# A change to a kernel

A Trainium2 kernel in raw Bass. Each change is traced through the code before it is run; then its result is given, and at the end why.

## The inputs

From the reference program:

~~~python
D_MODEL = 1024
BATCH = 1
SEQ = 512
DEPTH = 2
DEC_BATCH = 8
DEC_SEQ = 8
PAST_LEN = 2048
PAGE_SIZE = 128
N_META = 16
MLA_HEADS = 8
MLA_Q_RANK = 256
MLA_KV_RANK = 128
MLA_NOPE = 64
MLA_ROPE = 32
MLA_V = 64
MLA_SCALE = (MLA_NOPE + MLA_ROPE) ** -0.5
ROPE_THETA = 10000.0
Q_BLOCK = 128
GLA_HEADS = 4
GLA_DK = 32
GLA_DV = 64
GLA_GATE_RANK = 16
GLA_TAU = 16.0
ML_HEADS = 4
ML_DH = 64
ML_WIDTH = ML_HEADS * ML_DH
CONV_W = 4
CHUNK = 64
MIX_WIDTH = MLA_HEADS * MLA_V + GLA_HEADS * GLA_DV + ML_WIDTH
N_EXPERTS = 16
N_GROUPS = 4
E_PER_GROUP = N_EXPERTS // N_GROUPS
TOP_K = 2
D_EXPERT = 256
ALPHA = (2 * DEPTH) ** 0.25
BETA = (8 * DEPTH) ** -0.25
LN_EPS = 1e-5
RMS_EPS = 1e-6
IN_SIZES = (MLA_Q_RANK, MLA_KV_RANK, MLA_ROPE,
            GLA_HEADS * GLA_DK, GLA_HEADS * GLA_DK, GLA_HEADS * GLA_DV, GLA_GATE_RANK, GLA_HEADS * GLA_DV,
            ML_WIDTH, ML_WIDTH, ML_HEADS, ML_HEADS, ML_WIDTH)
D_IN = sum(IN_SIZES)
~~~

The reference program's inputs, by name, type and shape:

~~~text
x_prompt: float32 [1, 512, 1024]
x_sample: float32 [8, 8, 1024]
cache_kv_latent: float32 [2, 160, 128, 128]
cache_k_rope: float32 [2, 160, 128, 32]
state_gla: float32 [2, 8, 4, 32, 64]
state_mlstm_C: float32 [2, 8, 4, 64, 64]
state_mlstm_n: float32 [2, 8, 4, 64]
state_mlstm_m: float32 [2, 8, 4]
state_mlstm_conv: float32 [2, 8, 3, 256]
page_table: int32 [8, 16]
meta_tokens: float32 [16, 1024]
ln_in_g: float32 [1024]
ln_in_b: float32 [1024]
w_in: float32 [2, 1024, 1976]
mla_q_norm: float32 [2, 256]
mla_w_uq: float32 [2, 256, 768]
mla_kv_norm: float32 [2, 128]
mla_w_ukv: float32 [2, 128, 1024]
gla_w_a: float32 [2, 16, 128]
gla_b_a: float32 [2, 128]
gla_norm: float32 [2, 64]
ml_conv_w: float32 [2, 4, 256]
ml_conv_b: float32 [2, 256]
ml_w_q: float32 [2, 4, 64, 64]
ml_w_k: float32 [2, 4, 64, 64]
ml_b_i: float32 [2, 4]
ml_b_f: float32 [2, 4]
ml_norm: float32 [2, 256]
ml_skip: float32 [2, 256]
w_out: float32 [2, 1024, 1024]
ln1_g: float32 [2, 1024]
ln1_b: float32 [2, 1024]
ln2_g: float32 [2, 1024]
ln2_b: float32 [2, 1024]
router_w: float32 [1024, 16]
router_bias: float32 [16]
moe_w_gate: float32 [2, 16, 1024, 256]
moe_w_up: float32 [2, 16, 1024, 256]
moe_w_down: float32 [2, 16, 256, 1024]
~~~

## The kernel

This version passes the check below. Parts that the changes do not touch are left out, as marked.

~~~python
from contextlib import ExitStack
import numpy as np
import concourse.bass as bass
from concourse import mybir
F32 = mybir.dt.float32
I32 = mybir.dt.int32
BF16 = mybir.dt.bfloat16
ALU = mybir.AluOpType
ACT = mybir.ActivationFunctionType
AX = mybir.AxisListType
P = 128
D = 1024
KD = D // P
DEPTH = 2
N_META, SEQ = 16, 512
TP = N_META + SEQ
NSEQ, TS = 8, 8
T = TP + NSEQ * TS
HALF = T // 2
TT = -(-T // P)
LAST = T - (TT - 1) * P
H = 8
LAT, ROPE, NOPE, MV = 128, 32, 64, 64
PAST, PAGE = 2048, 128
NPAGES = PAST // PAGE
POOL = NSEQ * NPAGES * 5 // 4
KEYS_ROW = 16
ROWS_PAGE = PAGE // KEYS_ROW
SCALE = float((NOPE + ROPE) ** -0.5)
GK, GV, GH = 32, 64, 4
GR = 16
TAU = 16.0
MH, DH = 4, 64
CONV = 4
C = 66
NCH = TP // C
NS = NSEQ * TS
E = 16
F = 256
ALPHA = float((2 * DEPTH) ** 0.25)
LN_EPS, RMS_EPS = 1e-5, 1e-6
NEG = -1.0e30
QT = 16
QB = [(0, QT)] + [(QT + P * i, QT + P * (i + 1)) for i in range(4)]
UNITS = [(j, i) for j in range(4) for i in (4, 3, 2, 1)] + [(0, 0)]
NU = len(UNITS)
NOVER = 2 * T // P
NTILE = E + NOVER
SH = [slice(0, HALF), slice(HALF, T)]
COL = dict(cq=0, ckv=256, kr=384, gq=416, gk=544, gv=672, ga=928, gr=944, mu=1200, mv=1456, mi=1712, mo=1720)
CHUNKS = [("mu", 0), ("mu", 1), ("gq", 0), ("gk", 0), ("gv", 0), ("gv", 1), ("mv", 0), ("mv", 1),
          ("gr", 0), ("gr", 1), ("mo", 0), ("mo", 1), ("cq", 0), ("cq", 1), ("ckv", 0)]
EARLY = 8
NTAIL = (CONV - 1) * (1 + NSEQ)
NSLOT = 4
PARTS = [slice(0, 3 * P), slice(3 * P, T)]
TILES = [(0, 1, 2), (3, 4)]
SMALL = 104
VEC = [("q_norm", 2), ("kv_norm", 1), ("b_a", 1), ("gla_norm", 1), ("conv_w", 8), ("conv_b", 2), ("ml_norm", 2),
# ... lines 60 to 66 left out
NVEC = _n + 2 * KD
VW = dict(VEC)
def shape_constants():
# ... lines 70 to 72 left out
    def put(name, a):
        nonlocal n
        a = np.asarray(a, f).reshape(a.shape[0], -1)
        full = np.zeros((P, a.shape[1]), f)
        full[:a.shape[0]] = a
        at[name] = (n, a.shape[1])
        n += a.shape[1]
        out.append(full)
# ... lines 81 to 98 left out
    put("before", p[:, None] < p[None, :])
    put("token", p[:, None] + P * np.arange(TT)[None, :])
    put("expert_slot", np.repeat(P * np.arange(E)[None, :], P, 0))
    put("over_slot", np.repeat((E - 1) * P - P * np.arange(E)[None, :], P, 0))
    put("iota", np.repeat(np.arange(P)[None, :], P, 0))
    k4 = np.arange(4)
    put("earlier4", np.repeat((k4[None, :, None] > k4[None, None, :]), P, 0))
# ... lines 106 to 116 left out
    pos = np.concatenate([np.arange(TP), np.tile(PAST + np.arange(TS), NSEQ)]).astype(f)
    ang = (pos[None, :] * inv[:, None]).astype(f)
    put("cos", np.tile(np.cos(ang), (8, 1)))
    put("sin", np.tile(np.concatenate([-np.sin(ang), np.sin(ang)], 0), (4, 1)))
    return np.concatenate(out, 1).astype(f), at
def build(nc, I, O, at, ncols):
    with ExitStack() as ctx:
        def sb(name, shape, dt=F32):
            return ctx.enter_context(nc.sbuf_tensor(name, shape, dt))[tuple(slice(None) for _ in shape)]
        sems = {}
        def S(name):
            if name not in sems:
                sems[name] = ctx.enter_context(nc.semaphore(name))
            return sems[name]
        const = sb("const", [P, ncols])
        def cst(name, rows=P):
            a, w = at[name]
            return const[0:rows, a:a + w]
# ... lines 135 to 151 left out
        OVN = 28900
        over = sb("over", [P, OVN])
        ps = ctx.enter_context(nc.psum_tensor("ps", [P, 8, 512], F32))
        def col(name, l, k=0):
            r = VROW[name] + (l * VW[name] if name in VW else 0) + k
            return vec[:, r:r + 1]
        class Area:
            def __init__(self, start):
                self.n = start
            def get(self, *dims):
                w = int(np.prod(dims))
                v = over[:, self.n:self.n + w]
                self.n += w
                assert self.n <= OVN, self.n
                if len(dims) == 2:
                    v = v.rearrange("p (a b) -> p a b", b=dims[1])
                elif len(dims) == 3:
                    v = v.rearrange("p (a b c) -> p a b c", b=dims[1], c=dims[2])
                elif len(dims) == 4:
                    v = v.rearrange("p (a b c d) -> p a b c d", b=dims[1], c=dims[2], d=dims[3])
                return v
        zflat = zT.rearrange("p a b -> p (a b)")
        mflat = mix.rearrange("p a b -> p (a b)")
        def tok(t, rows=P, cols=slice(0, D)):
            v = zflat[0:rows, t * D:(t + 1) * D] if t < 4 else mflat[0:rows, 0:D]
            return v[:, cols]
        def rows_of(t):
            return P if t < TT - 1 else LAST
# ... lines 180 to 241 left out
        NPB = 3
# ... lines 243 to 284 left out
        prod, below = lists.get(2, TT, E), lists.get(E, TT - 1)
        row12, pairs = lists.get(2, TT), lists.get(TT, 4, 6)
        beaten = lists.get(TT, 4, 4)
        assert lists.n <= moe.n - 2 * D
        hot = xgT.rearrange("p a k n -> p (a k n)")[:, 0:2 * TT * P].rearrange("p (x t n) -> p x t n", x=2, t=TT)
        yg = over[:, 0:2 * TT * D].rearrange("p (a b) -> p a b", b=D)
        assert 2 * TT * D <= 2 * KD * 2 * F + 2 * 2 * D
# ... lines 292 to 313 left out
        x_rows = nc.dram_tensor("x_rows", [T, D], F32, kind="Internal").ap()
        y_rows = nc.dram_tensor("y_rows", [NTILE * P, D], F32, kind="Internal").ap()
        def projection(j):
            name, part = CHUNKS[j]
            return dict(cq=cq, gv=gv, gr=gr, mv=mv, mo=mo)[name][:, part, :] if name not in ("ckv", "gq", "gk") \
                else dict(ckv=ckv, gq=gq, gk=gk)[name]
        def late_halves(c):
            n = 2 * (len(CHUNKS) - EARLY)
            two = n - (NCH + 1)
            first = 2 * c if c < two else two + c
            return [(x, EARLY + (first + x) // 2, (first + x) % 2) for x in range(2 if c < two else 1)]
        plan = []
        index = {}
        def nth(g):
            return sum(1 for c in plan[:g + 1] if c == plan[g])
        rel_sem = {"A": S("released_by_scalar"), "D": S("released_by_vector")}
        filled = S("bank_filled")
        def full(eng, key):
            eng.wait_ge(filled, index[key] + 1)
        def bank(key):
            return ps[:, index[key] % 8, :]
        def rel(ins, key, who):
            assert plan[index[key]] == who, key
            ins.then_inc(rel_sem[who], 1)
        barriers = {}
        def barrier(eng, name):
            barriers[name] = barriers.get(name, 0) + 1
            eng.drain().then_inc(S("stage_ended"), 1)
            eng.wait_ge(S("stage_ended"), 5 * barriers[name])
        def fetches(l, e):
            return l * len(range(e % 3, E, 3)) + e // 3 + 1
        wlast = {}
        def wseq(l, what, j):
            return l * (len(CHUNKS) + NSLOT) + (j if what == "in" else len(CHUNKS) + j)
        block_ = ctx.enter_context(nc.Block())
        @block_.tensor
        def _(pe):
            mm = nc.tensor.matmul
            waited = {}
            def wait(name, v):
                pe.wait_ge(S(name), v)
            def released(g):
                c = plan[g]
                v = nth(g)
                if waited.get(c, 0) < v:
                    waited[c] = v
                    pe.wait_ge(rel_sem[c], v)
            def group(key, consumer):
                g = len(plan)
                plan.append(consumer)
                index[key] = g
                if g >= 8:
                    released(g - 8)
                return ps[:, g % 8, :]
            def drained(key):
                released(index[key])
            def done(ins):
                ins.then_inc(filled, 1)
            def tr(out, in_, n):
                return nc.tensor.transpose(out, in_, ident[0:n, 0:n])
# ... lines 374 to 377 left out
            def to_features(n):
                wait("rows_normed", n + 1)
                wait("odd_rows_normed", n + 1)
                for k in range(KD):
                    for x in range(2):
                        b = group(("xin", n, k, x), "DA"[k % 2])
                        for t in ((0, 1, 2, 3), (4,))[x]:
                            q = rows_of(t)
                            i = tr(b[:, (t % 4) * P:(t % 4) * P + q], tok(t, q, slice(k * P, (k + 1) * P)), q)
                        done(i)
            to_features(0)
            for l in range(DEPTH):
                barrier(pe, "pe")
                def project(j, h):
                    u = wseq(l, "in", j)
                    wait(f"wslot{u % NSLOT}", 16 * (u // NSLOT + 1))
                    b = group(("in", l, j, h), "DA"[h] if CHUNKS[j][0] != "mu" else "A")
                    for k in range(KD):
                        i = mm(b[:, 0:HALF], wslot[:, u % NSLOT, k, :], xT[:, k, SH[h]], start=(k == 0), stop=(k == KD - 1))
                    done(i)
                    wlast[u] = ("in", l, j, 1)
# ... lines 399 to 576 left out
                def query(m):
                    for h in range(2):
                        b = group(("q", l, m, h), ("AD"[h] if m < 4 else "A" if m < 6 else "D"))
                        for k in range(2):
                            i = mm(b[:, 0:HALF], wuq[:, k, m * P:(m + 1) * P], cq[:, k, SH[h]], start=(k == 0), stop=(k == 1))
                        done(i)
# ... lines 583 to 704 left out
                def queries(buf, rows, sq_):
                    return buf[rows, sq_, :, :].rearrange("p h t -> p (h t)")
# ... lines 707 to 728 left out
                def probs_turned(p_):
                    wait("ps_exp", l * (NSEQ // 2) + p_ + 1)
                    for q in range(4):
                        b = group(("psT", l, p_, q), "DA"[q % 2])
                        for k in range(4):
                            i = tr(b[:, k * P:(k + 1) * P], psm[:, (4 * q + k) * P:(4 * q + k + 1) * P], P)
                        done(i)
                    b = group(("psT", l, p_, 4), "D")
                    done(tr(b[0:QT, 0:P], psm[:, PAST:PAST + QT], P))
# ... lines 738 to 751 left out
                def latents_turned(p_):
                    wait("so_scaled", l * (NSEQ // 2) + p_ + 1)
                    b = group(("oT", l, p_), "A")
                    done(tr(b[:, 0:P], osb, P))
# ... lines 756 to 787 left out
                    for k in range(KD):
                        i = mm(b[:, 0:w], weights[:, k, :], mix[:, k, PARTS[part]], start=(k == 0), stop=(k == KD - 1))
                    done(i)
                def sums_turned(t):
                    part = 0 if t < 3 else 1
                    o, q = (t - 3 * part) * P, rows_of(t)
                    drained(("out", l, part, KD - 1))
                    for x in range(2):
                        b = group(("zr", l, t, x), "DA"[x])
                        for k in range(4):
                            i = tr(b[0:q, k * P:(k + 1) * P], zs[part][:, 4 * x + k, o:o + q], P)
                        done(i)
                def features_turned(part):
                    wait("low_normed", TT * l + TILES[part][-1] + 1)
                    wait("high_normed", TT * l + TILES[part][-1] + 1)
                    for k in range(KD):
                        b = group(("xf", l, part, k), "DA"[k % 2])
                        for a, t in enumerate(TILES[part]):
                            q = rows_of(t)
                            i = tr(b[:, a * P:a * P + q], rn[0:q, t, k * P:(k + 1) * P], q)
                        done(i)
                def routed(part):
                    drained(("xf", l, part, KD - 2))
                    drained(("xf", l, part, KD - 1))
                    b = group(("route", l, part), "A")
                    for a, t in enumerate(TILES[part]):
                        r = rows_of(t)
                        for k in range(KD):
                            i = mm(b[0:r, a * E:(a + 1) * E], xT[:, k, t * P:t * P + r], routerw[:, k, :], start=(k == 0), stop=(k == KD - 1))
                    done(i)
                def rows_turned(t):
                    q = rows_of(t)
                    drained(("xf", l, t // 3, KD - 2))
                    drained(("xf", l, t // 3, KD - 1))
                    for x in range(2):
                        b = group(("xt", l, t, x), "A")
                        for k in range(4):
                            i = tr(b[0:q, k * P:(k + 1) * P], xT[:, 4 * x + k, t * P:t * P + q], P)
                        done(i)
                for m in range(KD):
                    out_projection(0, m)
                for t in range(3):
                    out_projection(1, t)
                    sums_turned(t)
                for m in range(3, 6):
                    out_projection(1, m)
                features_turned(0)
                out_projection(1, 6)
                for t in range(3):
                    rows_turned(t)
                out_projection(1, 7)
                sums_turned(3)
                sums_turned(4)
                routed(0)
                features_turned(1)
                routed(1)
                rows_turned(3)
                rows_turned(4)
                wait("onehots", l + 1)
                b = group(("rank", l), "D")
                mm(b[:, 0:4 * E], cst("before"), r4[:, 0:4, :], start=True, stop=False)
                mm(b[:, 4 * E:TT * E], cst("before")[0:LAST, :], r4[0:LAST, 4, :], start=False, stop=False)
                mm(b[:, TT * E:(TT + 1) * E], ones, r4[:, 0, :], start=False, stop=False)
                mm(b[:, E:TT * E], ones, r4[:, 0:1, :].to_broadcast([P, 4, E]), start=False, stop=False)
                for t in range(1, 4):
                    mm(b[:, (t + 1) * E:(TT + 1) * E], ones, r4[:, t:t + 1, :].to_broadcast([P, TT - t, E]), start=False, stop=False)
                done(mm(b[:, TT * E:(TT + 1) * E], ones[0:LAST, :], r4[0:LAST, 4, :], start=False, stop=True))
                wait("rows_hot", l + 1)
                b = group(("tokens", l), "D")
                for t in range(TT):
                    r = rows_of(t)
                    for x in range(2):
                        i = mm(b[:, 0:NTILE], hot[0:r, x, t, :], in_tile[0:r, x, t, :], start=(t + x == 0), stop=(t == TT - 1 and x == 1))
                done(i)
                def turn(e):
                    wait(f"x_fetched{e % 3}", 16 * fetches(l, e))
                    for x in range(2):
                        b = group(("xg", l, e, x), "A")
                        for k in range(4):
                            i = tr(b[:, k * P:(k + 1) * P], xg[:, e % 3, (4 * x + k) * P:(4 * x + k + 1) * P], P)
                        done(i)
                def up(e):
                    wait(f"wgu{e % 2}", 32 * ((l * E + e) // 2 + 1))
                    for x in range(2):
                        drained(("xg", l, e, x))
                    b = group(("up", l, e), "D")
                    for k in range(KD):
                        i = mm(b, xgT[:, e % 2, k, :], wgu[:, e % 2, k, :], start=(k == 0), stop=(k == KD - 1))
                    done(i)
                def turn_h(e):
                    wait("h_done", l * E + e + 1)
                    b = group(("hT", l, e), "D")
                    for f in range(2):
                        i = tr(b[:, f * P:(f + 1) * P], hh[:, e % 2, f * P:(f + 1) * P], P)
                    done(i)
                def down(e):
                    wait(f"wdn{e % 2}", 16 * ((l * E + e) // 2 + 1))
                    drained(("hT", l, e))
                    for x in range(2):
                        b = group(("dn", l, e, x), "A")
                        for f in range(2):
                            i = mm(b, hT[:, e % 2, f, :], wdn[:, e % 2, f, x * 512:(x + 1) * 512], start=(f == 0), stop=(f == 1))
                        done(i)
                turn(0)
                for e in range(E + 1):
                    if e >= 1:
                        turn_h(e - 1)
                    if e < E:
                        up(e)
                    if e + 1 < E:
                        turn(e + 1)
                    if e >= 1:
                        down(e - 1)
                barrier(pe, "pe")
                def overflow(k, count):
                    with pe.If(count > k):
                        pe.wait_ge(S(f"over_fetched_{l}"), 16 * (k + 1))
                        for c in range(KD):
                            i = tr(ps[:, c // 4, (c % 4) * P:(c % 4 + 1) * P], xg[:, 1, c * P:(c + 1) * P], P)
                        i.then_inc(S(f"over_x_turned_{l}"), 1)
                        pe.wait_ge(S(f"over_x_copied_{l}"), k + 1)
                        pe.wait_ge(S(f"over_weights_{l}"), 48 * (k + 1))
                        for c in range(KD):
                            i = mm(ps[:, 2, :], xgT[:, 0, c, :], wgu[:, 0, c, :], start=(c == 0), stop=(c == KD - 1))
                        i.then_inc(S(f"over_up_{l}"), 1)
                        pe.wait_ge(S(f"over_h_{l}"), k + 1)
                        for f in range(2):
                            i = tr(ps[:, 3, f * P:(f + 1) * P], hh[:, 0, f * P:(f + 1) * P], P)
                        i.then_inc(S(f"over_h_turned_{l}"), 1)
                        pe.wait_ge(S(f"over_h_copied_{l}"), k + 1)
                        for x in range(2):
                            for f in range(2):
                                i = mm(ps[:, 4 + x, :], hT[:, 0, f, :], wdn[:, 0, f, x * 512:(x + 1) * 512], start=(f == 0), stop=(f == 1))
                        i.then_inc(S(f"over_down_{l}"), 1)
                        if k + 1 < NOVER:
                            overflow(k + 1, count)
                overflow(0, pe.value_load(dyn[0:1, NOVER:NOVER + 1], min_val=0, max_val=NOVER))
# ... lines 925 to 928 left out
        def drained_by_other(eng, key):
            eng.wait_ge(rel_sem[plan[index[key]]], nth(index[key]))
        @block_.scalar
        def _(act):
            f_ = nc.scalar.activation
            def sig(ins, name, k=1):
                ins.then_inc(S(name), k)
            def log_of(key, out, scale, eps):
                full(act, key)
                rel(f_(out, bank(key)[:, 0:HALF], ACT.Ln, bias=eps, scale=scale), key, "A")
            def copy(key, dst, src, scale=None):
                full(act, key)
                if scale is None:
                    rel(f_(dst, src, ACT.Copy), key, "A")
                else:
                    rel(f_(dst, src, ACT.Copy, scale=scale), key, "A")
            copy("vec", vec[:, :], bank("vec")[:, 0:P])
            act.drain().then_inc(S("vec_ready"), 1)
            def root_of_rows(n, rows=True):
                act.wait_ge(S("rows_var"), n + 1)
                f_(rstd, bnag[:, :, 1], ACT.Ln, bias=cst("epsln"))
                act.drain()
                sig(f_(rstd, rstd, ACT.Exp, scale=-0.5), "rows_root")
                if not rows:
                    return
                act.wait_ge(S("rows_shift"), n + 1)
                for t in range(1, TT, 2):
                    q = rows_of(t)
                    f_(tok(t, q), tok(t, q), ACT.Identity, bias=shift[0:q, t:t + 1], scale=rstd[0:q, t:t + 1])
                act.drain().then_inc(S("odd_rows_normed"), 1)
            def to_features(n, g, b, l):
                for k in range(1, KD, 2):
                    for x in range(2):
                        key = ("xin", n, k, x)
                        full(act, key)
                        q = slice(0, 512) if x == 0 else slice(512, T)
                        rel(f_(xT[:, k, q], bank(key)[:, 0:q.stop - q.start], ACT.Identity, bias=col(b, l, k), scale=col(g, l, k)), key, "A")
            root_of_rows(0)
            to_features(0, "ln_in_g", "ln_in_b", 0)
            for l in range(DEPTH):
# ... lines 969 to 980 left out
                def projected(j):
                    copy(("in", l, j, 1), projection(j)[:, SH[1]], bank(("in", l, j, 1))[:, 0:HALF])
# ... lines 983 to 1077 left out
                def query(m, h):
                    key = ("q", l, m, h)
                    full(act, key)
                    for a in range(2):
                        i = f_(qh[0:64, 2 * m + a, SH[h]], bank(key)[64 * a:64 * a + 64, 0:HALF], ACT.Copy, scale=SCALE)
                    rel(i, key, "A")
# ... lines 1084 to 1107 left out
                for step in range(NU + 2):
                    if step < NU:
                        u = step
                        W = QB[UNITS[u][1]][1]
# ... lines 1112 to 1138 left out
                def keys_turned(p_):
                    for s in range(2):
                        for jj in (1, 3):
                            copy(("kT", l, p_, s, jj), kT[:, s, jj * 512:(jj + 1) * 512], bank(("kT", l, p_, s, jj)))
                    copy(("krT", l, p_, 1), krT[:, 1, :], bank(("krT", l, p_, 1)))
                def exps_of(p_):
                    act.wait_ge(S("ps_max"), l * (NSEQ // 2) + p_ + 1)
                    for q in range(5):
                        key = ("ss", l, p_, q) if q < 4 else ("sn", l, p_)
                        w = 512 if q < 4 else QT
                        full(act, key)
                        i = f_(psm[:, q * 512:q * 512 + w], bank(key)[:, 0:w], ACT.Exp, bias=nmx[:, 0:1],
                               accum_out=sums[:, q:q + 1])
                        rel(i, key, "A")
                    act.drain().then_inc(S("ps_exp"), 1)
# ... lines 1154 to 1165 left out
                def root(t):
                    q = rows_of(t)
                    act.wait_ge(S("row_variance"), TT * l + t + 1)
                    f_(rstd[0:q, t:t + 1], bnag[0:q, t, 1:2], ACT.Sqrt, bias=cst("epsln", q))
                    act.drain().then_inc(S("row_deviation"), 1)
                def high_normed(t):
                    q = rows_of(t)
                    act.wait_ge(S("row_shift"), TT * l + t + 1)
                    key = ("zr", l, t, 1)
                    full(act, key)
                    rel(f_(rn[0:q, t, 512:D], bank(key)[0:q, :], ACT.Identity, bias=shift[0:q, t:t + 1], scale=rstd[0:q, t:t + 1]), key, "A")
                    act.drain().then_inc(S("high_normed"), 1)
                def features(part):
                    n = PARTS[part].stop - PARTS[part].start
                    for k in range(1, KD, 2):
                        key = ("xf", l, part, k)
                        full(act, key)
                        rel(f_(xT[:, k, PARTS[part]], bank(key)[:, 0:n], ACT.Identity, bias=col("ln1_b", l, k), scale=col("ln1_g", l, k)), key, "A")
                def rows_turned(t):
                    q = rows_of(t)
                    for x in range(2):
                        copy(("xt", l, t, x), tok(t, q, slice(512 * x, 512 * x + 512)), bank(("xt", l, t, x))[0:q, :])
# ... lines 1188 to 1211 left out
                def x_in(e):
                    for x in range(2):
                        copy(("xg", l, e, x), xgT[:, e % 2, 4 * x:4 * x + 4, :], bank(("xg", l, e, x)).rearrange("p (k n) -> p k n", k=4))
                def gate_exp(e):
                    full(act, ("up", l, e))
                    if l * E + e >= 2:
                        act.wait_ge(S("h_done"), l * E + e - 1)
                    sig(f_(eh[:, e % 2, :], bank(("up", l, e))[:, 0:F], ACT.Exp, scale=-1.0), "hg_exp")
                def y_out(e):
                    n = l * E + e
                    if n >= 2:
                        act.wait_ge(S(f"y_written{e % 2}"), 16 * (n // 2))
                    for x in range(2):
                        copy(("dn", l, e, x), yt[:, e % 2, x * 512:(x + 1) * 512], bank(("dn", l, e, x)))
                    act.drain().then_inc(S("y_copied"), 1)
                    act.wait_ge(S("y_copied"), n + 1)
                    act.dma_start(y_rows[e * P:(e + 1) * P, :], yt[:, e % 2, :]).then_inc(S(f"y_written{e % 2}"), 16)
# ... lines 1229 to 1260 left out
        def _(dve):
            v = nc.vector
            tt, ts_, stt = v.tensor_tensor, v.tensor_scalar, v.scalar_tensor_tensor
            def sig(name):
                dve.drain().then_inc(S(name), 1)
            def copy(key, dst, src):
                full(dve, key)
                rel(v.tensor_copy(dst, src), key, "D")
            def one_over_one_plus(x):
                ts_(x, x, 1.0, None, ALU.add)
                dve.drain()
                v.reciprocal(x, x)
                dve.drain()
            def row_sums(t):
                q = rows_of(t)
                for x in range(2):
                    v.bn_stats(bnst[0:q, t, x, :], tok(t, q, slice(512 * x, 512 * x + 512)))
            def variances():
                dve.drain()
                for t in range(TT):
                    q = rows_of(t)
                    v.bn_aggr(bnag[0:q, t, :], bnst[0:q, t, :, :])
                sig("rows_var")
            def norm_rows(n):
                variances()
                dve.wait_ge(S("rows_root"), n + 1)
                stt(shift, bnag[:, :, 0], -1.0, rstd, ALU.mult, ALU.mult)
                sig("rows_shift")
                for t in range(0, TT, 2):
                    q = rows_of(t)
                    ts_(tok(t, q), tok(t, q), bnag[0:q, t, 0:1], rstd[0:q, t:t + 1], ALU.subtract, ALU.mult)
                sig("rows_normed")
            def to_features(n, g, b, l):
                for k in range(0, KD, 2):
                    for x in range(2):
                        key = ("xin", n, k, x)
                        full(dve, key)
                        q = slice(0, 512) if x == 0 else slice(512, T)
                        rel(ts_(xT[:, k, q], bank(key)[:, 0:q.stop - q.start], col(g, l, k), col(b, l, k), ALU.mult, ALU.add), key, "D")
# ... lines 1300 to 1310 left out
            for l in range(DEPTH):
                barrier(dve, "dve")
                def projected(j):
                    copy(("in", l, j, 0), projection(j)[:, SH[0]], bank(("in", l, j, 0))[:, 0:HALF])
# ... lines 1315 to 1400 left out
                def divide(c):
                    cs = slice(c * C, min((c + 1) * C, T))
                    num, den = nd[:, 0, :, cs], nd[:, 1, :, cs]
                    stt(den, den, -1.0, den, ALU.mult, ALU.max)
                    dve.drain()
                    tt(den, den, enmb[:, :, cs], ALU.max)
                    dve.drain()
                    v.reciprocal(den, den)
                    dve.drain()
                    tt(num, num, den, ALU.mult)
                    dve.drain()
# ... lines 1412 to 1559 left out
                for step in range(NU + 3):
                    if step < NU:
                        u = step
                        W = QB[UNITS[u][1]][1]
# ... lines 1564 to 1576 left out
                    if 1 <= step <= NU:
                        u = step - 1
                        W = QB[UNITS[u][1]][1]
# ... lines 1580 to 1604 left out
                def keys_turned(p_):
                    for s in range(2):
                        for jj in (0, 2):
                            copy(("kT", l, p_, s, jj), kT[:, s, jj * 512:(jj + 1) * 512], bank(("kT", l, p_, s, jj)))
                        if s == 0:
                            copy(("krT", l, p_, 0), krT[:, 0, :], bank(("krT", l, p_, 0)))
                def maxima_of(p_):
                    for q in range(5):
                        key = ("ss", l, p_, q) if q < 4 else ("sn", l, p_)
                        full(dve, key)
                        v.tensor_reduce(mx[:, q:q + 1], bank(key)[:, 0:(512 if q < 4 else QT)], AX.X, ALU.max)
                    dve.drain()
                    v.tensor_reduce(nmx[:, 0:1], mx[:, 0:5], AX.X, ALU.max, negate=True)
                    sig("ps_max")
# ... lines 1619 to 1640 left out
                def summed(part, m):
                    key = ("out", l, part, m)
                    full(dve, key)
                    n = PARTS[part].stop - PARTS[part].start
                    rel(stt(zs[part][:, m, :], xT[:, m, PARTS[part]], ALPHA, bank(key)[:, 0:n], ALU.mult, ALU.add), key, "D")
                def moments(t):
                    q = rows_of(t)
                    for x in range(2):
                        full(dve, ("zr", l, t, x))
                        v.bn_stats(bnst[0:q, t, x, :], bank(("zr", l, t, x))[0:q, :])
                    dve.drain()
                    v.bn_aggr(bnag[0:q, t, :], bnst[0:q, t, :, :])
                    sig("row_variance")
                def low_normed(t):
                    q = rows_of(t)
                    dve.wait_ge(S("row_deviation"), TT * l + t + 1)
                    v.reciprocal(rstd[0:q, t:t + 1], rstd[0:q, t:t + 1])
                    dve.drain()
                    stt(shift[0:q, t:t + 1], bnag[0:q, t, 0:1], -1.0, rstd[0:q, t:t + 1], ALU.mult, ALU.mult)
                    sig("row_shift")
                    key = ("zr", l, t, 0)
                    rel(ts_(rn[0:q, t, 0:512], bank(key)[0:q, :], bnag[0:q, t, 0:1], rstd[0:q, t:t + 1], ALU.subtract, ALU.mult), key, "D")
                    sig("low_normed")
                def features(part):
                    n = PARTS[part].stop - PARTS[part].start
                    for k in range(0, KD, 2):
                        key = ("xf", l, part, k)
                        full(dve, key)
                        rel(ts_(xT[:, k, PARTS[part]], bank(key)[:, 0:n], col("ln1_g", l, k), col("ln1_b", l, k), ALU.mult, ALU.add), key, "D")
# ... lines 1670 to 1688 left out
                dve.drain()
                se = sel.rearrange("p t (g e) -> p t g e", e=4)
                tt(pairs[:, :, :, 0:2], se[:, :, :, 0:4:2], se[:, :, :, 1:4:2], ALU.add)
                tt(pairs[:, :, :, 2:4], se[:, :, :, 0:2], se[:, :, :, 2:4], ALU.add)
                tt(pairs[:, :, :, 4], se[:, :, :, 0], se[:, :, :, 3], ALU.add)
                tt(pairs[:, :, :, 5], se[:, :, :, 1], se[:, :, :, 2], ALU.add)
                dve.drain()
                v.tensor_reduce(gs, pairs, AX.X, ALU.max)
                sg4 = sel.rearrange("p t (g e) -> p (t g) e", e=4)
                other = sg4.unsqueeze(2).to_broadcast([P, 4 * TT, 4, 4])
                own = sg4.unsqueeze(3).to_broadcast([P, 4 * TT, 4, 4])
                tt(ties, other, own, ALU.is_ge)
                dve.drain()
                v.tensor_reduce(gmax, gs, AX.X, ALU.max)
                tt(beats, other, own, ALU.is_gt)
                dve.drain()
                tt(gf, gs, gmax.unsqueeze(2).to_broadcast([P, TT, 4]), ALU.is_equal)
                tt(ties.rearrange("p g a b -> p g (a b)"), ties.rearrange("p g a b -> p g (a b)"),
                   cst("earlier4").unsqueeze(1).to_broadcast([P, 4 * TT, 16]), ALU.mult)
                dve.drain()
                v.tensor_tensor_scan(gn.rearrange("p t g -> p (t g)"), cst("reset4"), gf.rearrange("p t g -> p (t g)"), 0.0, ALU.mult, ALU.add)
                tt(beats, beats, ties, ALU.max)
                dve.drain()
                stt(gf, gn, 1.0, gf, ALU.is_equal, ALU.mult)
                v.tensor_reduce(beaten.rearrange("p t g e -> p (t g) e"), beats, AX.X, ALU.add)
                dve.drain()
                rank_ = beaten.rearrange("p t g e -> p (t g) e")
                g_of = gf.rearrange("p t g -> p (t g)").unsqueeze(2).to_broadcast([P, 4 * TT, 4])
                flat4 = lambda a: a.rearrange("p t (g e) -> p (t g) e", e=4)
                stt(flat4(r4), rank_, 2.0, g_of, ALU.is_lt, ALU.mult)
                dve.drain().then_inc(S("onehots"), 1)
                for x in range(2):
                    stt(flat4(r12[:, x]), rank_, float(x), g_of, ALU.is_equal, ALU.mult)
                key = ("rank", l)
                full(dve, key)
                rk = bank(key)[:, 0:TT * E].rearrange("p (t e) -> p t e", e=E)
                tot = bank(key)[:, TT * E:(TT + 1) * E]
                stt(below, tot.unsqueeze(2).to_broadcast([P, E, TT - 1]), 1.0 / P,
                    cst("iota")[:, 1:TT].unsqueeze(1).to_broadcast([P, E, TT - 1]), ALU.mult, ALU.is_gt)
                ts_(r3, rk, float(P), None, ALU.is_ge)
                dve.drain()
                v.tensor_reduce(ov, below, AX.X, ALU.add)
                dve.drain()
                v.tensor_tensor_scan(ovi, ones[:, 0:E], ov, 0.0, ALU.mult, ALU.add)
                dve.drain()
                tt(ob, ovi, ov, ALU.subtract)
                dve.drain()
                stt(ob, ob, float(P), cst("over_slot"), ALU.mult, ALU.add)
                dve.drain()
                tt(r3, r3, ob.unsqueeze(1).to_broadcast([P, TT, E]), ALU.mult)
                dve.drain()
                tt(r3, r3, cst("expert_slot").unsqueeze(1).to_broadcast([P, TT, E]), ALU.add)
                dve.drain()
                rel(tt(r3, rk, r3, ALU.add), key, "D")
                dve.drain()
                for x in range(2):
                    tt(prod[:, x], r12[:, x], r3, ALU.mult)
                dve.drain()
                v.tensor_reduce(slotf, prod, AX.X, ALU.add)
                dve.drain()
                for x in range(2):
                    stt(reach[:, x], slotf[:, x, :].unsqueeze(2).to_broadcast([P, TT, NTILE + 1]), 1.0 / P,
                        cst("iota")[:, 0:NTILE + 1].unsqueeze(1).to_broadcast([P, TT, NTILE + 1]), ALU.mult, ALU.is_ge)
                dve.drain()
                v.tensor_reduce(row12, reach[:, :, :, 1:NTILE + 1], AX.X, ALU.add)
                tt(in_tile, reach[:, :, :, 0:NTILE], reach[:, :, :, 1:NTILE + 1], ALU.subtract)
                dve.drain()
                stt(row12, row12, -float(P), slotf, ALU.mult, ALU.add)
                dve.drain()
                for t in range(TT):
                    for x in range(2):
                        ts_(hot[:, x, t, :], cst("iota"), row12[:, x, t:t + 1], cst("token")[:, t:t + 1], ALU.is_equal, ALU.mult)
                sig("rows_hot")
                v.tensor_copy(slot, slotf)
                key = ("tokens", l)
                full(dve, key)
                rel(v.tensor_copy(fetch, bank(key)[:, 0:NTILE]), key, "D")
                sig("tokens_listed")
                for x in range(2):
                    tt(prod[:, x], r12[:, x], sc, ALU.mult)
                tt(tcmp, ovi.unsqueeze(1).to_broadcast([P, NOVER, E]), cst("iota")[:, 0:NOVER].unsqueeze(2).to_broadcast([P, NOVER, E]), ALU.is_le)
                dve.drain()
                v.tensor_reduce(gate, prod, AX.X, ALU.add)
                v.tensor_reduce(tef[:, 0:NOVER], tcmp, AX.X, ALU.add)
                dve.drain()
                tt(gmax, gate[:, 0, :], gate[:, 1, :], ALU.add)
                ts_(dyn[:, 0:NOVER], tef[:, 0:NOVER], float(E - 1), None, ALU.min)
                v.tensor_copy(dyn[:, NOVER:NOVER + 1], ovi[:, E - 1:E])
                sig("overflow_known")
                v.reciprocal(gmax, gmax)
                dve.drain()
                tt(gate, gate, gmax.unsqueeze(1).to_broadcast([P, 2, TT]), ALU.mult)
                dve.wait_ge(S("x_rows_written"), 48 * (l + 1))
                for t in range(TT):
                    q = rows_of(t)
                    ts_(tok(t, q), tok(t, q), ALPHA, None, ALU.mult)
                def gated(e_h, hg, hu, out):
                    ts_(e_h, e_h, 1.0, None, ALU.add)
                    dve.drain()
                    v.reciprocal(e_h, e_h)
                    dve.drain()
                    tt(e_h, hg, e_h, ALU.mult)
                    dve.drain()
                    return tt(out, hu, e_h, ALU.mult)
                def hidden(e):
                    dve.wait_ge(S("hg_exp"), l * E + e + 1)
                    key = ("up", l, e)
                    b = bank(key)
                    rel(gated(eh[:, e % 2, :], b[:, 0:F], b[:, F:2 * F], hh[:, e % 2, :]), key, "D")
                    sig("h_done")
                for e in range(E + 1):
                    if e >= 1:
                        key = ("hT", l, e - 1)
                        copy(key, hT[:, (e - 1) % 2, :, :], bank(key)[:, 0:2 * P].rearrange("p (f n) -> p f n", f=2))
                    if e < E:
                        hidden(e)
                barrier(dve, "dve")
                def overflow(k, count):
                    with dve.If(count > k):
                        dve.wait_ge(S(f"over_exp_{l}"), k + 1)
                        gated(eh[:, 0, :], ps[:, 2, 0:F], ps[:, 2, F:2 * F], hh[:, 0, :]).then_inc(S(f"over_h_{l}"), 1)
                        dve.wait_ge(S(f"over_h_turned_{l}"), k + 1)
                        v.tensor_copy(hT[:, 0, :, :], ps[:, 3, 0:2 * P].rearrange("p (f n) -> p f n", f=2)).then_inc(S(f"over_h_copied_{l}"), 1)
                        if k + 1 < NOVER:
                            overflow(k + 1, count)
                overflow(0, dve.value_load(dyn[0:1, NOVER:NOVER + 1], min_val=0, max_val=NOVER))
                barrier(dve, "dve")
                for t in range(TT):
                    q = rows_of(t)
                    for x in range(2):
                        n = 2 * t + x
                        dve.wait_ge(S(f"y_fetched{n}"), 16 * (l + 1))
                        stt(tok(t, q), yg[0:q, n, :], gate[0:q, x, t:t + 1], tok(t, q), ALU.mult, ALU.add)
                        dve.drain()
                    row_sums(t)
                if l + 1 < DEPTH:
                    norm_rows(l + 1)
                    to_features(l + 1, "ln2_g", "ln2_b", l)
                else:
# ... lines 1828 to 1840 left out
        def _(pool):
            g = nc.gpsimd
            g.memset(vecrows[:, :], 0.0)
            g.memset(over[:, 0:D], 0.0)
            pool.drain().then_inc(S("vec_zeroed"), 1)
            for l in range(DEPTH):
                barrier(pool, "pool")
                g.memset(wsm[:, :, 80:96], 0.0)
                for z in (wqk, qm, mqm, mup[:, :, 0:CONV - 1], sg, cn):
                    g.memset(z, 0.0)
                g.memset(vaug[:, :, DH:2 * DH], 1.0)
                pool.drain().then_inc(S("rec_zeroed"), 1)
                def out(dst, src):
                    return pool.dma_start(dst, src, allow_slow_non_contiguous=True).then_inc(S("states_out"), 16)
                pool.wait_ge(S("mu_ready"), l + 1)
                for c in range(2):
                    g.tensor_copy(tail[:, c, 0:CONV - 1], mup[:, c, TP:TP + CONV - 1])
                    g.tensor_copy(tail[:, c, CONV - 1:NTAIL].rearrange("p (s k) -> p s k", s=NSEQ), mus[:, c, :, TS:TS + CONV - 1])
                pool.drain().then_inc(S("conv_tails"), 1)
                drained_by_other(pool, ("tailT", l))
                for c in range(2):
                    fs = slice(c * P, (c + 1) * P)
                    out(O["p_conv"][l, 0][:, fs], vecrows[32 * c:32 * c + CONV - 1, :])
                    out(O["s_conv"][l].rearrange("s k w -> (s k) w")[:, fs], vecrows[32 * c + CONV - 1:32 * c + NTAIL, :])
                pool.wait_ge(S("rows_logs"), l + 1)
                out(O["p_m"][l, 0].rearrange("(h a) -> h a", a=1), rowm[:, TP - 1:TP])
                out(O["s_m"][l].rearrange("s h -> h s"), rowm[:, TP + TS - 1:T:TS])
                pool.wait_ge(S("gla_state"), (NCH + 1) * (l + 1))
                out(O["p_gla"][l, 0].rearrange("h k v -> (h k) v"), sg)
                out(O["s_gla"][l].rearrange("s h k v -> (h k) s v"), sgs)
                pool.wait_ge(S("ml_state"), (NCH + 1) * (l + 1))
                for j in range(2):
                    g.tensor_copy(tail[:, j, NTAIL:NTAIL + 1], cn[:, j, DH:DH + 1])
                    g.tensor_copy(tail[:, j, NTAIL + 1:], cns[:, j, :, DH])
                pool.drain().then_inc(S("n_tails"), 1)
                for j in range(2):
                    hs = slice(2 * j, 2 * j + 2)
                    out(O["p_C"][l, 0, hs].rearrange("h d v -> (h d) v"), cn[:, j, 0:DH])
                    out(O["s_C"][l][:, hs].rearrange("s h d v -> (h d) s v"), cns[:, j, :, 0:DH])
                barrier(pool, "pool")
                drained_by_other(pool, ("tailN", l))
                for j in range(2):
                    out(O["p_n"][l].rearrange("a h d -> a (h d)")[:, j * P:(j + 1) * P], vecrows[64 + 32 * j:65 + 32 * j, :])
                    out(O["s_n"][l].rearrange("s h d -> s (h d)")[:, j * P:(j + 1) * P], vecrows[65 + 32 * j:65 + 32 * j + NSEQ, :])
                pool.wait_ge(S("key_rotated"), l + 1)
                g.tensor_copy(kh[64:96, :, :], kro[64:96, 0:TP].unsqueeze(1).to_broadcast([ROPE, H, TP]))
                pool.drain().then_inc(S("keys_spread"), 1)
                for p_ in range(NSEQ // 2):
                    if p_ == 0:
                        pool.wait_ge(S("states_out"), 16 * 16 * (l + 1))
                        pool.wait_ge(S("rows_to_gather"), l + 1)
                        pool.wait_ge(S("q_rotated"), l + 1)
                    if p_ == 1:
                        pool.wait_ge(filled, index[("qlat", l)] + 1)
                    if p_ >= 2:
                        pool.wait_ge(filled, index[("so", l, p_ - 2)] + 1)
                    for s in range(2):
                        sq_ = 2 * p_ + s
                        off = bass.IndirectOffsetOnAxis(ap=idx[:, sq_:sq_ + 1], axis=0)
                        g.indirect_dma_start(kgs[p_ % 2][:, s, :], None,
                                             I["cache_kv_latent"].rearrange("l n (a b) r -> (l n a) (b r)", b=KEYS_ROW), off)\
                            .then_inc(S(f"pages{s}_{p_ % 2}"), 16)
                        g.indirect_dma_start(krgs[p_ % 2][:, s, :], None,
                                             I["cache_k_rope"].rearrange("l n (a b) r -> (l n a) (b r)", b=KEYS_ROW), off)\
                            .then_inc(S(f"pages{s}_{p_ % 2}"), 16)
                barrier(pool, "pool")
                def rows_at(ids):
                    return bass.IndirectOffsetOnAxis(ap=ids, axis=0)
                pool.wait_ge(S("tokens_listed"), l + 1)
                pool.wait_ge(S("x_rows_written"), 48 * (l + 1))
                for e in range(E):
                    if e >= 3:
                        pool.wait_ge(filled, index[("xg", l, e - 3, 1)] + 1)
                    g.indirect_dma_start(xg[:, e % 3, :], None, x_rows, rows_at(fetch[:, e:e + 1])).then_inc(S(f"x_fetched{e % 3}"), 16)
                def fetch_overflow(k):
                    g.indirect_dma_start(xg[:, 1, :], None, x_rows, rows_at(fetch[:, E + k:E + k + 1])).then_inc(S(f"over_fetched_{l}"), 16)
                pool.wait_ge(S("overflow_known"), l + 1)
                count = pool.value_load(dyn[0:1, NOVER:NOVER + 1], min_val=0, max_val=NOVER)
                with pool.If(count > 0):
                    pool.wait_ge(filled, index[("xg", l, E - 3, 1)] + 1)
                    fetch_overflow(0)
                barrier(pool, "pool")
                def overflow(k, count):
                    with pool.If(count > k):
                        if k:
                            pool.wait_ge(S(f"over_x_turned_{l}"), k)
                            fetch_overflow(k)
                        if k + 1 < NOVER:
                            overflow(k + 1, count)
                overflow(0, count)
                barrier(pool, "pool")
                for t in range(TT):
                    q = rows_of(t)
                    for x in range(2):
                        n = 2 * t + x
                        g.indirect_dma_start(yg[0:q, n, :], None, y_rows, rows_at(slot[0:q, x, t:t + 1])).then_inc(S(f"y_fetched{n}"), 16)
            barrier(pool, "pool")
        @block_.sync
        def _(sp):
            def ld(dst, src, name):
                return sp.dma_start(dst, src, allow_slow_non_contiguous=True).then_inc(S(name), 16)
            def load_slot(u):
                per = len(CHUNKS) + NSLOT
                l, j = u // per, u % per
                if u >= NSLOT:
                    sp.wait_ge(filled, index[wlast[u - NSLOT]] + 1)
                if j < len(CHUNKS):
                    c0 = COL[CHUNKS[j][0]] + P * CHUNKS[j][1]
                    src = I["w_in"][l][:, c0:c0 + P]
                else:
                    m = j - len(CHUNKS)
                    src = I["w_out"][l][:, m * P:(m + 1) * P]
                ld(wslot[:, u % NSLOT, :, :], src.rearrange("(k p) c -> p k c", p=P), f"wslot{u % NSLOT}")
            x = I["x_prompt"][0]
            full4 = zflat[:, 0:4 * D].rearrange("p (t d) -> p t d", d=D)
            ld(tok(0)[0:N_META], I["meta_tokens"], "x_loaded")
            ld(tok(0)[N_META:P], x[0:P - N_META, :], "x_loaded")
            ld(full4[:, 1:4, :], x[P - N_META:4 * P - N_META, :].rearrange("(t p) d -> p t d", p=P), "x_loaded")
            ld(tok(4)[0:N_META], x[4 * P - N_META:SEQ, :], "x_loaded")
            ld(tok(4)[N_META:N_META + NS], I["x_sample"].rearrange("s t d -> (s t) d"), "x_loaded")
            ld(const[:, :], I["consts"], "const_loaded")
            sp.wait_ge(S("vec_zeroed"), 1)
            src = dict(q_norm="mla_q_norm", kv_norm="mla_kv_norm", b_a="gla_b_a", conv_w="ml_conv_w", conv_b="ml_conv_b",
                       ml_norm="ml_norm", ml_skip="ml_skip", ln1_g="ln1_g", ln1_b="ln1_b", ln2_g="ln2_g", ln2_b="ln2_b")
            for name, w in VEC:
                r = VROW[name]
                if name == "gla_norm":
                    for a in range(2):
                        ld(vecrows[r:r + DEPTH, 64 * a:64 * a + 64], I["gla_norm"], "vec_loaded")
                elif name == "conv_w":
                    ld(vecrows[r:r + DEPTH * w, :], I["ml_conv_w"].rearrange("l i (k p) -> (l i k) p", p=P), "vec_loaded")
                else:
                    ld(vecrows[r:r + DEPTH * w, :], I[src[name]].rearrange("l (k p) -> (l k) p", p=P), "vec_loaded")
            for name in ("ln_in_g", "ln_in_b"):
                r = VROW[name]
                ld(vecrows[r:r + KD, :], I[name].rearrange("(k p) -> k p", p=P), "vec_loaded")
            ld(bif[:, 0:DEPTH], I["ml_b_i"].rearrange("l h -> h l"), "vec_loaded")
            ld(bif[:, DEPTH:2 * DEPTH], I["ml_b_f"].rearrange("l h -> h l"), "vec_loaded")
            def load_state_rows(l):
                ld(srow[0:24, :], I["state_mlstm_conv"][l].rearrange("s k w -> (s k) w"), "state_rows_loaded")
                ld(srow[24:32, :], I["state_mlstm_n"][l].rearrange("s h d -> s (h d)"), "state_rows_loaded")
# ... lines 1982 to 2033 left out
                def load_expert(e):
                    if e >= 2:
                        sp.wait_ge(filled, index[("up", l, e - 2)] + 1)
                    for x, nm in enumerate(("moe_w_gate", "moe_w_up")):
                        ld(wgu[:, e % 2, :, x * F:(x + 1) * F], I[nm][l, e].rearrange("(k p) f -> p k f", p=P), f"wgu{e % 2}")
                    if e >= 2:
                        sp.wait_ge(filled, index[("dn", l, e - 2, 1)] + 1)
                    ld(wdn[:, e % 2, :, :], I["moe_w_down"][l, e].rearrange("(k p) d -> p k d", p=P), f"wdn{e % 2}")
# ... lines 2042 to 2059 left out
                def load_overflow(k):
                    e = sp.value_load(dyn[0:1, k:k + 1], min_val=0, max_val=E - 1)
                    for x, nm in enumerate(("moe_w_gate", "moe_w_up")):
                        ld(wgu[:, 0, :, x * F:(x + 1) * F], I[nm][l][bass.ds(e, 1)].rearrange("a (k p) f -> p (a k) f", p=P), f"over_weights_{l}")
                    ld(wdn[:, 0, :, :], I["moe_w_down"][l][bass.ds(e, 1)].rearrange("a (k p) d -> p (a k) d", p=P), f"over_weights_{l}")
# ... lines 2065 to 2070 left out
                def overflow(k, count):
                    with sp.If(count > k):
                        if k:
                            sp.wait_ge(S(f"over_down_{l}"), k)
                            load_overflow(k)
                        if k + 1 < NOVER:
                            overflow(k + 1, count)
# ... lines 2078 to 2090 left out
_INS = ["x_prompt", "x_sample", "cache_kv_latent", "cache_k_rope", "state_gla", "state_mlstm_C", "state_mlstm_n",
# ... lines 2092 to 2095 left out
def _states(b, rows):
    return [(DEPTH, b, rows, LAT), (DEPTH, b, rows, ROPE), (DEPTH, b, GH, GK, GV), (DEPTH, b, MH, DH, DH), (DEPTH, b, MH, DH),
            (DEPTH, b, MH), (DEPTH, b, CONV - 1, MH * DH)]
_STATE = ["kv", "kr", "gla", "C", "n", "m", "conv"]
_OUTS = [("y_prompt", (1, SEQ, D)), ("y_sample", (NSEQ, TS, D))]
_OUTS += [("p_" + n, s) for n, s in zip(_STATE, _states(1, TP))] + [("s_" + n, s) for n, s in zip(_STATE, _states(NSEQ, TS))]
def kernel(**inputs):
# ... lines 2103 to 2109 left out
    ins["consts"] = nc.dram_tensor("in_consts", table.shape, _mybir.dt.float32, kind="ExternalInput").ap()
    for name in _INS:
        a = _np.ascontiguousarray(inputs[name])
        arrays["in_" + name] = a
        ins[name] = nc.dram_tensor("in_" + name, a.shape, _mybir.dt.from_np(a.dtype), kind="ExternalInput").ap()
    for name, shape in _OUTS:
        outs[name] = nc.dram_tensor("out_" + name, shape, _mybir.dt.float32, kind="ExternalOutput").ap()
# ... lines 2117 to 2120 left out
~~~

## The check

Each version is built for the chip and then run in the instruction-level simulator with its race detector on. The run must end, and the outputs must be finite and agree with the reference within bounds. A version can fail by a data race, a semaphore race, a deadlock, NaN or inf, wrong values, a read of memory that it has not written, or a refusal by the build. The simulator fills memory that was never written with NaN and refuses most reads of bytes that still belong to an earlier tile. The race detector takes semaphore waits and drains, with what follows from them, as order. Queue order serves between TensorE's matmuls and transposes, except in the row-tile case below; on another engine it does not order a compute instruction's write after an earlier compute instruction's read, whatever the distance. It also counts as data races, when nothing orders them, two engines on one PSUM bank and 32-partition quadrant, reads included; two matmuls from different row tiles of one tiling mode into one bank and quadrant; and two Pool instructions in which different Q7 cores both read or both write the same 16 partitions, the cores being counted from each operand's start partition. A wait on an engine's compute instruction covers its earlier compute instructions. Most reads of SBUF or PSUM bytes last written under another tensor's name are refused, padding included.

## Change 1, to the kernel above

~~~diff
--- before.py
+++ after.py
@@ -853,6 +853,7 @@
                     mm(b[:, (t + 1) * E:(TT + 1) * E], ones, r4[:, t:t + 1, :].to_broadcast([P, TT - t, E]), start=False, stop=False)
                 done(mm(b[:, TT * E:(TT + 1) * E], ones[0:LAST, :], r4[0:LAST, 4, :], start=False, stop=True))
                 wait("rows_hot", l + 1)
+                wait("second_rows_hot", l + 1)
                 b = group(("tokens", l), "D")
                 for t in range(TT):
                     r = rows_of(t)
@@ -1754,9 +1755,9 @@
                 tt(in_tile, reach[:, :, :, 0:NTILE], reach[:, :, :, 1:NTILE + 1], ALU.subtract)
                 dve.drain()
                 stt(row12, row12, -float(P), slotf, ALU.mult, ALU.add)
-                dve.drain()
+                sig("rows_known")
                 for t in range(TT):
-                    for x in range(2):
+                    for x in range(1):
                         ts_(hot[:, x, t, :], cst("iota"), row12[:, x, t:t + 1], cst("token")[:, t:t + 1], ALU.is_equal, ALU.mult)
                 sig("rows_hot")
                 v.tensor_copy(slot, slotf)
@@ -1906,6 +1907,10 @@
                 barrier(pool, "pool")
                 def rows_at(ids):
                     return bass.IndirectOffsetOnAxis(ap=ids, axis=0)
+                pool.wait_ge(S("rows_known"), l + 1)
+                for t in range(TT):
+                    g.tensor_scalar(hot[:, 1, t, :], cst("iota"), row12[:, 1, t:t + 1], cst("token")[:, t:t + 1], ALU.is_equal, ALU.mult)
+                pool.drain().then_inc(S("second_rows_hot"), 1)
                 pool.wait_ge(S("tokens_listed"), l + 1)
                 pool.wait_ge(S("x_rows_written"), 48 * (l + 1))
                 for e in range(E):
~~~

### Trace

1. The diff, hunk by hunk.
 - PE: `wait("second_rows_hot", l + 1)` is added before `group(("tokens", l), "D")`. It touches one new semaphore.
 - DVE: the drain after the last `stt(row12, ...)` becomes `sig("rows_known")`, and the hot loop becomes `for x in range(1)`. These lines touch `row12`, `hot` and one new semaphore.
 - Pool: after the barrier and `rows_at`, it waits for `rows_known`, runs five `g.tensor_scalar` instructions into `hot[:, 1, t, :]`, then drains and increments `second_rows_hot`.

2. Is every element of `hot` still written? `hot` is `xgT` columns 0 to 1279, viewed as x=2, t=5, n=128. DVE writes x=0: columns 0-127 at t=0, 256-383 at t=2, 512-639 at t=4. Pool writes x=1: 640-767 at t=0, 896-1023 at t=2, 1152-1279 at t=4. The halves are disjoint and together cover 1280 columns. The formula is unchanged: iota equal to `row12[:, 1, t]`, times `token[:, t]`. The token matmuls accumulate the same ten products.

3. Does removing the drain expose `row12` to DVE itself? `sig` is `dve.drain().then_inc(S(name), 1)`, so the drain remains and now carries the increment. DVE's x=0 reads stay behind it, and Pool's reads follow the final `stt` through the semaphore.

4. Semaphore values. At l=0 DVE raises `rows_known` to 1 and Pool waits for 1; Pool raises `second_rows_hot` to 1 and PE waits for 1. At l=1, the last trip, all of these are 2. Each has one incrementing engine. The all-engine barriers, each needing five more increments, separate the l=0 wait from the l=1 increment. Each wait therefore has one matching increment.

5. Can the new waits close a cycle? Pool needs DVE up to `rows_known`. DVE needs `full(dve, ("rank", l))`, whose matmuls PE issues before `wait("rows_hot")` and the new wait. PE then needs Pool's drain. Pool previously stood at `tokens_listed` in this stage and now does its work first, and nothing before `rows_known` needs anything Pool issues later in the stage. The chain PE rank, DVE, Pool, PE tokens, DVE `tokens_listed`, Pool fetch is acyclic. Putting the Pool block after its `tokens_listed` wait would be cyclic; here it stands before.

6. Could Pool overwrite an older use of the `xgT` bytes? Its predecessor event is DVE's drain immediately before the old x=1 writes. Everything ordered before DVE's old writes is ordered before Pool's writes, directly or through the barrier, and DVE's own earlier accesses are drained. Aliases in the omitted allocation lines therefore gain no earlier overlap at this point.

7. Could a later writer overtake Pool? ACT writes `xgT` in `x_in(e)` after `full(act, ("xg", l, e, x))`. For e=0 that fill comes from PE after the token matmuls, hence after `second_rows_hot`. e=8 and e=15 come later still. DVE's next operations are `slot` from `slotf`, then `full(dve, ("tokens", l))`. The writes to `fetch`, `prod`, `tcmp`, `gate` and `gmax` lie behind that fill, so even an aliased `tcmp` cannot race Pool's reads. `slot` was already written beside the PE's reads of the hot lists; its own location is in left-out lines.

8. Could a DMA overwrite `row12` while Pool reads it? Pool's `xg` gathers for e=0, 1, 2 are issued after Pool's own drain. Expert weights for e=0 and 1 have no printed wait on the hot lists, while e=2 waits for `("up", l, 0)`, behind the tokens. The early loads were already free to run alongside DVE's `row12` accesses; their exact placement is in left-out lines. `assert lists.n <= moe.n - 2 * D` keeps the lists below the upper part of the area.

9. Are the Pool operands legal? Source, output and both pointer scalars are SBUF, all starting at partition 0; no PSUM is named. Shapes are [128,128] with two [128,1] scalars, `row12` and `token`, and the tables are built as float32. The declared dtype of `xgT` is in left-out lines, but DVE writes the other half with the same form. The Trainium skill's GPSIMD Engine Reference calls elementwise work on this engine slow and grants it SBUF access; it does not say whether this comparison is refused.

10. Do Q7 cores collide? All five instructions start every operand at partition 0, so core k keeps partitions 16k to 16k+15. The earlier `kh[64:96]` copy starts at 64, but a drain and barriers separate it. No instruction reads another's output, and the final drain covers all five before PE's wait.

11. Are the rows beyond LAST=80 at t=4 dangerous? The old DVE write also covered all 128 rows of `row12`, and PE reads `hot[0:r]` with r=80. No unwritten name enters.

12. No fault was found. The riskiest access is Pool's write to `hot[:, 1]` in `xgT`, closed before by `rows_known` and afterwards by `wait("second_rows_hot", l + 1)` ahead of the token and `xg` groups. What remains is a builder rule on the Pool comparison or the omitted semaphore total. The forecast is a pass.

Verdict before the run: it passes the check (chance of passing: 87 in 100).

### Result

The version passed the check. It also gave the right result on a Trainium2 chip.

## Why change 1 passed

A near version deadlocked:

~~~text
DeadlockException: Deadlock detected!
simulate(): machine quiescent with 51 timeline(s) still parked — deadlock:
  core 0 I-10044: parked on SemWait { wait: SyncWait { sync_type: semaphore, id: 102, ant_name: Some("bank_filled"), wait_mode: sem_ge_imm, wait_value: Some(464), wait_reg: None }, receive_overhead_ns: 7 }
  core 0 I-12091: parked on SemWait { wait: SyncWait { sync_type: semaphore, id: 235, ant_name: Some("tokens_listed"), wait_mode: sem_ge_imm, wait_value: Some(1), wait_reg: None }, receive_overhead_ns: 8 }
[cut]
~~~

From that version to this one:

~~~diff
--- before.py
+++ after.py
@@ -1908,9 +1908,9 @@
                 def rows_at(ids):
                     return bass.IndirectOffsetOnAxis(ap=ids, axis=0)
-                pool.wait_ge(S("tokens_listed"), l + 1)
                 pool.wait_ge(S("rows_known"), l + 1)
                 for t in range(TT):
                     g.tensor_scalar(hot[:, 1, t, :], cst("iota"), row12[:, 1, t:t + 1], cst("token")[:, t:t + 1], ALU.is_equal, ALU.mult)
                 pool.drain().then_inc(S("second_rows_hot"), 1)
+                pool.wait_ge(S("tokens_listed"), l + 1)
                 pool.wait_ge(S("x_rows_written"), 48 * (l + 1))
                 for e in range(E):
~~~

The split could most easily have broken in the order of Pool's two waits. In this version Pool waits for `rows_known`, writes `hot[:, 1, t, :]` for five values of t, drains into `second_rows_hot`, and only then meets `pool.wait_ge(S("tokens_listed"), l + 1)`.

The code decides the case. PE runs the `("tokens", l)` group only after `wait("second_rows_hot", l + 1)`. DVE raises `tokens_listed` only after `full(dve, key)` on that group. So `tokens_listed` depends on Pool's own drain.

The near version put the `tokens_listed` wait first, which closes the ring Pool, PE, DVE, Pool. Its message shows I-12091 parked on `tokens_listed` for value 1, the l=0 pass, which is likely Pool, and I-10044 parked on `bank_filled` for 464, likely a consumer of a bank that PE never filled. The PE wait itself is not in the printed part.

The data stay ordered too: the `sig("rows_known")` drain publishes `row12`, and PE's new wait stands before its reads of `hot` and before the `xg` groups whose copies overwrite `xgT`.

The trace in hindsight. The forecast was right. Step 5 decided it: it traced the chain and named the cyclic placement that the near version has. Step 8 is loose where it says that the assert keeps the lists below the upper part of the area: the line ends the lists at least 2048 columns before the allocation counter `moe.n`, and what lies there is in left-out lines. The result settles the doubts left open in steps 8 and 9: no race on `row12`, and the build accepts the Pool comparison. Steps 6, 7, 8 and 9 rested partly on left-out lines.

To carry over. When part of a producer's work moves to another engine, place it before any wait on that engine which is met only after a consumer of that work has run; follow the new semaphore through the consumer back to each wait ahead of the moved block.
